# A change to a kernel

A Trainium2 kernel in Tile. Each change is traced through the code before it is run; then its result is given, and at the end why.

## The inputs

From the reference program:

~~~python
D_MODEL = 1024
BATCH = 1
SEQ = 256
DEPTH = 2
MIX_WIDTH = 2 * D_MODEL
RET_WIDTH = MIX_WIDTH // 4
SSD_WIDTH = MIX_WIDTH // 2
FOX_WIDTH = MIX_WIDTH // 4
RET_HEAD_DIM = 128
RET_HEADS = RET_WIDTH // RET_HEAD_DIM
SSD_HEAD_DIM = 64
SSD_HEADS = SSD_WIDTH // SSD_HEAD_DIM
SSD_GROUPS = 2
SSD_STATE = 128
CONV_K = 4
CONV_DIM = SSD_WIDTH + 2 * SSD_GROUPS * SSD_STATE
FOX_HEAD_DIM = 64
FOX_HEADS = FOX_WIDTH // FOX_HEAD_DIM
CHUNK = 128
Q_BLOCK = 128
ROPE_BASE = 10000.0
EPS = 1e-6
IN_SIZES = (RET_WIDTH, RET_WIDTH, RET_WIDTH, RET_WIDTH,
            CONV_DIM, SSD_HEADS, SSD_WIDTH,
            FOX_WIDTH, FOX_WIDTH, FOX_WIDTH, FOX_WIDTH,
            FOX_HEADS)
N_IN = sum(IN_SIZES)
IN_OFFSETS = tuple(int(v) for v in np.cumsum(IN_SIZES)[:-1])
GRID_W = 64
CTX_LEN = 256
CONV_DIM_2 = 512
CONV_K_2 = 31
MLSTM_HEADS = 4
MLSTM_DIM = 1024
MLSTM_HEAD_DIM = MLSTM_DIM // MLSTM_HEADS
MLSTM_CHUNK = 64
M_INIT = -1e30
ATTN_HEADS = 8
ATTN_KV_HEADS = 2
def setup_inputs(seed=0):
    out = dict(first_inputs(seed))
    for name, value in second_inputs(seed + 1).items():
        if name != "x":
            out[name + "_2"] = value
    return out
def setup_inputs(seed=0):
    import zlib
    import numpy as np
    out = dict(_drawn_inputs(seed))
    spreads = {}
    factors = {'norm_g': 5.324,
     'conv_b': 6.723,
     'd_skip': 9.439,
     'ssd_norm_g': 8.0,
     'b_forget': 3.666,
     'norm1_w_2': 7.552,
     'norm2_w_2': 6.51,
     'branch_gate_b_2': 8.0,
     'conv_dw_b_2': 8.0,
     'conv_ln_w_2': 8.0,
     'conv_ln_b_2': 8.0,
     'mlstm_norm_w_2': 8.0,
     'q_norm_w_2': 8.0,
     'k_norm_w_2': 8.0,
     'ffn_conv_b_2': 7.051}
    for name, (base, spread) in spreads.items():
        noise = np.random.default_rng([zlib.crc32(name.encode()), seed]).standard_normal(out[name].shape)
        drawn = base * np.exp(spread * noise) if base else spread * noise
        out[name] = jnp.asarray(drawn.astype(out[name].dtype))
    for name, factor in factors.items():
        out[name] = (out[name] * factor).astype(out[name].dtype)
    return out
~~~

## The kernel

This version passes the check below. Parts that the changes do not touch are left out, as marked.

~~~python
import math
from collections import deque
from contextlib import ExitStack, contextmanager, nullcontext
import numpy as np
import concourse.bass as bass
import concourse.tile as tile
from concourse import mybir
F32 = mybir.dt.float32
FR = mybir.dt.float32r
I32 = mybir.dt.int32
AF = mybir.ActivationFunctionType
ALU = mybir.AluOpType
AX = mybir.AxisListType
PSUM = bass.MemoryType.PSUM
P = 128
KD = 8
SEQ = 256
EPS = 1e-6
NEG = -1e30
LOOKAHEAD = 2
FILLS = ((1, 1, 4), (1, 1, 5), (2, 0, 3), (2, 0, 10), (2, 0, 11), (2, 1, 4), (2, 1, 5), (2, 1, 10), (2, 1, 11))
ON_PE = FILLS + tuple((1, 0, r) for r in range(4))
ADA_AT = ((12, 69, 2.2), (75, 138, 4.5), (196, 238, 1.3), (246, 310, 1.8), (375, 410, 1.5))
EXTRA = (3, 72, 244, 423)
MM_FFN = ("mm", "mm", "aux")
ADA_PLATE = 0
MOD_LATE = 180
AH = (1, 3, 1)
SSD_LATE = 150
PUMP = (2, 2, 2, 2, 2)
ZFIRST = 4
SPREAD = 0
BEHIND = ((1, 3), (3, 3), (3, 3))
ADA_LATE = 500
S4_BUFS = 26
RAW_BUFS = 3
X_LATE = 100
SKEW = 3
GATE_LATE = 1000
GATE_AFTER = 16
RATES = ((2.4, 0.9, 4.5), (2.4, 0.9, 4.5))
LATE = 4000
O_RQ, O_RK, O_RV, O_RG, O_XBC, O_DT, O_Z = 0, 512, 1024, 1536, 2048, 3584, 3600
O_FQ, O_FK, O_FV, O_FG, O_F = 4624, 5136, 5648, 6160, 6672
O_CU, O_MQ, O_MK, O_MV, O_MO, O_MG = 0, 1024, 2048, 3072, 4096, 5120
O_AQ, O_AK, O_AV, O_BG = 5136, 5648, 5776, 5904
D_FF = 2816
NFT = D_FF // P
FF_PHASES = ((0, 6), (6, 6), (12, 5), (17, 5))
FF_ORDER = (("up", 0), ("up", 1), ("down", 0), ("up", 2), ("down", 1), ("up", 3), ("down", 2), ("down", 3))
def _full(kt, r0=0):
    return ((r0, kt * P),)
def _plan1(l):
    s = []
    def f(c0, n=1):
        for i in range(n):
            s.append(("w_in", l, _full(8), ((c0 + P * i, P),)))
    def t(c0, n=1):
        for i in range(n):
            for half in range(2):
                s.append(("w_in", l, _full(4, 512 * half), ((c0 + 256 * i, 256),)))
    f(O_XBC + 1024, 4)
    s.append(("w_in", l, _full(8), ((O_DT, 16), (-1, 16), (O_F, 8), (-1, 88))))
    for n in range(8):
        f(O_XBC + P * n)
        f((O_FQ, O_FK)[n // 4] + P * (n % 4))
    t(O_FV, 2)
    t(O_RQ, 2)
    t(O_RK, 2)
    t(O_RV, 2)
    f(O_Z, ZFIRST)
# ... lines 72 to 79 left out
def _plan2(l):
# ... lines 81 to 105 left out
    def branch(b, name, rows, together=True):
        outs = [(name, l, rows, ((P * n, P),)) for n in range(8)]
# ... lines 108 to 143 left out
                        s.append((name, l, None, ((512 * r + P * q, P),)))
    return s
WPLAN = _plan1(0) + _plan1(1) + _plan2(0) + _plan2(1)
N_PLAN1 = len(_plan1(0) + _plan1(1))
APLAN = _ada_plan()
def _width(spec):
    if spec[2] is None:
        return 1024
    return sum(n for _, n in spec[2]) // P * sum(n for _, n in spec[3])
W_TOTAL = P * sum(_width(s) for s in WPLAN)
A_TOTAL = P * sum(_width(s) for s in APLAN)
def _pack(plan, total, inputs):
    out = np.empty(total, np.float32)
    o = 0
    for name, l, rows, cols in plan:
        w = inputs[name][l]
        if rows is None:
            out[o:o + P * 1024] = w[:, cols[0][0]:cols[0][0] + P].T.reshape(-1)
            o += P * 1024
            continue
        nr, ncol = sum(n for _, n in rows), sum(n for _, n in cols)
        dst = out[o:o + nr * ncol].reshape(P, nr // P, ncol).transpose(1, 0, 2)
        r = 0
        buf = np.empty((nr, ncol), np.float32)
        for r0, rn in rows:
            c = 0
            for c0, cn in cols:
                if c0 < 0:
                    buf[r:r + rn, c:c + cn] = 0.0
                else:
                    buf[r:r + rn, c:c + cn] = w[r0:r0 + rn, c0:c0 + cn]
                c += cn
            r += rn
        dst[...] = buf.reshape(nr // P, P, ncol)
        o += nr * ncol
    assert o == total
    return out
def _layout(*groups):
    lay, widths = {}, []
    for g, items in enumerate(groups):
        o = 0
        for name, n in items:
            lay[name] = (g, o, n)
            o += n
# ... lines 188 to 198 stand in the diff
    def put(name, a):
        g, o, n = VLAY[name]
        assert a.shape == (P, n), (name, a.shape, n)
        v[g][:, o:o + n] = a
    def col(a):
        return a.reshape(-1, P).T
    def cols(a):
        return np.concatenate([col(r) for r in a], axis=1)
    put("final_g", col(i["final_g"]))
    put("c3", np.stack([col(i["c"][0]), col(i["c_2"][0]), col(i["c_ctx_2"])], axis=2).reshape(P, 24))
    for l in range(2):
        put(f"norm_g{l}", col(i["norm_g"][l]))
        put(f"b_ada{l}", col(i["b_ada"][l]))
        put(f"conv_w{l}", cols(i["conv_w"][l]))
        put(f"conv_b{l}", col(i["conv_b"][l]))
        put(f"dskip{l}", col(np.repeat(i["d_skip"][l], 64)))
        put(f"ssd_g{l}", col(i["ssd_norm_g"][l]))
        b = np.zeros((P, 1), np.float32)
        b[0:16, 0] = i["dt_bias"][l]
        b[32:40, 0] = i["b_forget"][l]
        put(f"dtf_b{l}", b)
        b = np.zeros((P, 1), np.float32)
        b[0:16, 0] = i["a_log"][l]
        put(f"a_log{l}", b)
        put(f"ada_b2{l}", col(i["ada_b_2"][l]))
        put(f"norm12{l}", col(i["norm1_w_2"][l]))
        put(f"norm22{l}", col(i["norm2_w_2"][l]))
        put(f"bg_b2{l}", col(i["branch_gate_b_2"][l]))
        put(f"dw_w2{l}", cols(i["conv_dw_w_2"][l]))
        put(f"dw_b2{l}", col(i["conv_dw_b_2"][l]))
        put(f"ln_w2{l}", col(i["conv_ln_w_2"][l]))
        put(f"ln_b2{l}", col(i["conv_ln_b_2"][l]))
        b = np.zeros((P, 1), np.float32)
        for g in range(4):
            for j in range(4):
                b[32 * g + 4 * j:32 * g + 4 * j + 4, 0] = i["mlstm_gate_b_2"][l][4 * g:4 * g + 4]
        put(f"mg_b2{l}", b)
        put(f"m_norm2{l}", col(i["mlstm_norm_w_2"][l]))
        put(f"qn2{l}", np.broadcast_to(i["q_norm_w_2"][l], (P, 64)))
        put(f"kn2{l}", np.broadcast_to(i["k_norm_w_2"][l], (P, 64)))
# ... lines 239 to 244 stand in the diff
    (("rc", 128), ("rs", 128), ("mf", 128), ("mb", 128)),
    (("jm", 512),))
def _pack_const():
    c = [np.zeros((P, n)) for n in NC]
    def put(name, a):
        g, o, n = CLAY[name]
        c[g][:, o:o + n] = a
    j = np.arange(P)[:, None]
    i = np.arange(P)[None, :]
    put("ident", np.eye(P))
    r = np.arange(64)[None, :]
    put("ident2", (j % 64 == r).astype(np.float64))
    tri = (i >= j).astype(np.float64)
    put("cbmask", np.concatenate([tri, np.ones((P, P)), tri], axis=1) * 0.25)
    put("foxmask", np.where(i <= j, 0.0, NEG))
    s = np.ones((P, 1))
    s[32:64] = -1.0
    put("sgn", s)
    s = np.zeros((P, 1))
    s[32:64] = 1.0
    put("carry", s)
    put("freq", np.broadcast_to((10000.0 ** (-np.arange(64) / 64.0)).astype(np.float32), (P, 64)))
    lg = np.log1p(-2.0 ** (-5.0 - np.arange(4)))
    d = []
    for h in range(4):
        for off in (0, P):
            df = i + off - j
            d.append(np.where(df >= 0, np.exp(lg[h] * np.maximum(df, 0)), 0.0) * 128.0 ** -0.5)
    put("decay", np.concatenate(d, axis=1))
    inv = (10000.0 ** (-np.arange(16) / 16.0)).astype(np.float32)
    pos = np.arange(SEQ)
    ang = np.concatenate([(pos // 64)[:, None].astype(np.float32) * inv, (pos % 64)[:, None].astype(np.float32) * inv], axis=1)
    cos, sin = np.cos(ang.astype(np.float64)), np.sin(ang.astype(np.float64))
    cc = np.concatenate([cos, cos], axis=1).reshape(2, P, 64)
    ss = np.concatenate([-sin, sin], axis=1).reshape(2, P, 64)
    put("rc", cc.transpose(1, 0, 2).reshape(P, 128))
    put("rs", ss.transpose(1, 0, 2).reshape(P, 128))
    put("mf", np.where(i >= j, 0.0, NEG))
    put("mb", np.where(i <= j, 0.0, NEG))
    t = np.arange(512)
    jm = np.zeros((P, 512))
    order_b = (1, 0, 3, 2)
    for jt in range(4):
        for h in range(4):
# ... lines 289 to 292 left out
class Kern:
    def __init__(self, ctx, tc, wall, aall, vec, cst, xT, ctxT, pos, out, opts):
        self.ctx, self.tc, self.nc = ctx, tc, tc.nc
        self.wall, self.aall = wall, aall
        self.xT_d, self.ctxT_d, self.pos_d, self.out_d = xT, ctxT, pos, out
        self.opts = opts
        nc = self.nc
        pool = lambda name, bufs, **kw: ctx.enter_context(tc.tile_pool(name=name, bufs=bufs, **kw))
        self.cp = pool("const", 1)
        self.wp = pool("w", 3)
# ... lines 303 to 329 left out
        self.xc = None
    def load_group(self, pool, g, only=None):
        for what, store, widths, src in (("vec", self.vec, NV, self.vec_d), ("cst", self.cst, NC, self.cst_d)):
# ... lines 333 to 335 left out
            self.nc.sync.dma_start(out=store[g], in_=src[g])
# ... lines 337 to 354 left out
    def dumpx(self, name):
        if self.opts.get("dump") and name in self.opts["dump"]:
            d = self.nc.dram_tensor("dump_" + name, (P, KD, 512), F32, kind="ExternalOutput").ap()
            for k in range(KD):
                for sg in range(2):
                    if sg or self.xc:
# ... lines 361 to 370 left out
    def add(self, out, a, b):
        self.tt(out, a, b, ALU.add)
# ... lines 373 to 381 left out
    def act(self, out, a, f, scale=1.0, bias=0.0, accum=None):
        kw = {} if accum is None else {"accum_out": accum}
        self.nc.scalar.activation(out, a, f, bias=bias, scale=scale, **kw)
    def split(self, hi, lo, src):
        self.act(hi, src, AF.Copy)
        self.sub(lo, src, hi.bitcast(F32))
    def _fetch(self):
# ... lines 389 to 391 left out
        raw = self.wp.tile([P, 1024], F32, tag="raw", name="raw" + nm, bufs=RAW_BUFS)
# ... lines 393 to 397 left out
        else:
            hi = self.wp.tile([P, 1024], FR, tag="hi", name="hi" + nm)
            lo = self.wp.tile([P, 1024], FR, tag="lo", name="lo" + nm)
# ... lines 401 to 436 left out
    def fill(self, tags, after=None):
        if self.adaq_head() in FILLS:
            with self.tc.issue_after((after or self.last_mm).ins):
                self.ada_round(*self.adaq.popleft(), first=tags)
    def adaq_head(self):
        return self.adaq[0] if self.adaq else None
    def ada_until(self, which, l, r):
        while self.adaq and self.adaq[0] <= (which, l, r):
            self.ada_some()
# ... lines 446 to 487 left out
    def stat_rows(self, acc, T, scale, eps, tag="rstd", pt="tr"):
# ... lines 489 to 493 left out
        self.ts(v, ps[:, :nt], scale, ALU.mult, eps, ALU.add)
# ... lines 495 to 500 left out
    def squares(self, pool, src, T, gs=(None,)):
        accs = [self.tmp(pool, T, "acc") for _ in gs]
        for k, x in enumerate(src):
            for acc, g in zip(accs, gs):
                sq = self.tmp(pool, T, "sq") if k else acc
                self.act(sq, x, AF.Square, scale=1.0 if g is None else g[k])
                if k:
                    self.add(acc, acc, sq)
        return accs
    def tmp(self, pool, T, tag):
        self.tcount += 1
        if pool is self.b1:
            return pool.tile([P, T], F32, tag=tag, name=f"{tag}{self.tcount}", bufs=3 if tag == "modt" else 2)
        return self.t2(T, {"acc": "tA", "sq": "th", "modt": "tB"}[tag])
    def rms_bcast(self, pool, src, nk, T, mean_n, eps, pt="tr", between=None):
        r = self.stat_rows(self.squares(pool, src, T)[0], T, 1.0 / mean_n, eps, pt=pt)
# ... lines 517 to 519 left out
    def setup_ada(self):
# ... lines 521 to 524 left out
        c3 = self.v("c3")
        self.act(t, c3, AF.Tanh, scale=0.5)
        self.ts(t, t, 0.5, ALU.mult, 0.5, ALU.add)
        self.mul(self.cT[:, :, 0:3], t.rearrange("p (k c) -> p k c", c=3), c3.rearrange("p (k c) -> p k c", c=3))
    def ada_round(self, which, l, r, first=None):
        nc = self.nc
        nm = f"ada{which}{l}_{r}"
# ... lines 532 to 534 left out
        for q in range(4):
# ... lines 536 to 538 left out
            if q % m == 0:
# ... lines 540 to 543 left out
                else:
                    both = self.wp.tile([P, 1, 1024], F32, tag="ada", name=f"{nm}_{q}", bufs=2)
# ... lines 546 to 561 left out
        b = self.v(("b_ada%d" if which == 1 else "ada_b2%d") % l, 4 * r, 4)
# ... lines 563 to 569 left out
    def ada_step(self):
# ... lines 571 to 573 left out
        nm = f"ada{which}{l}_{r}"
# ... lines 575 to 579 left out
        raw = self.wp.tile([P, 1024], F32, tag="ada", name=f"{nm}_{q}", bufs=2)
# ... lines 581 to 584 left out
        b = self.v(("b_ada%d" if which == 1 else "ada_b2%d") % l, 4 * r, 4)
        with self.prio(ADA_LATE), self.tc.issue_after(self.last_lo.ins):
            for i, m in enumerate(mods):
                out = raw
                if i + 1 < which:
                    pool, tag = (self.late, "junk") if self.late else (self.b1, "cb10")
# ... lines 591 to 607 left out
    def modulate(self, pool, segs, dst):
        A = []
        for (src, t0, n, g, sc, sh, rb) in segs:
# ... lines 611 to 614 left out
        for k in range(KD):
            for a, (src, t0, n, g, sc, sh, rb) in zip(A, segs):
                t = self.tmp(pool, n, "modt")
                self.stt(t, src[k], a[:, k:k + 1], rb, ALU.mult, ALU.mult)
# ... lines 619 to 621 left out
    def softplus(self, z, tmp):
        a, e, s2, p = tmp
        self.stt(a, z, -1.0, z, ALU.mult, ALU.max)
        self.act(e, a, AF.Exp, scale=-1.0)
# ... lines 626 to 637 left out
    def rotary_tables(self):
# ... lines 639 to 643 left out
        mk = lambda s: self.b1.tile([P, 2, 64], F32, tag="rot_" + s, name="rot_" + s, bufs=1)
        ang, n, r = mk("ang"), mk("n"), mk("r")
        self.rcos = self.b1.tile([P, 2, 2, 64], F32, tag="rcos", name="rcos", bufs=1)
        self.rsin = self.b1.tile([P, 2, 2, 64], F32, tag="rsin", name="rsin", bufs=1)
# ... lines 648 to 654 left out
        c3 = 2 * math.pi - c1 - c2
        self.stt(r, n, -c1, ang, ALU.mult, ALU.add)
        self.stt(r, n, -c2, r, ALU.mult, ALU.add)
        self.stt(r, n, -c3, r, ALU.mult, ALU.add)
# ... lines 659 to 666 left out
    def bt(self, shape, tag, dt=F32, bufs=None):
        self.tcount += 1
        return self.b1.tile(shape, dt, tag=tag, name=f"{tag}_{self.tcount}", **({} if bufs is None else {"bufs": bufs}))
    def conv4(self, l, ps, n, dst):
# ... lines 671 to 673 left out
        self.act(y, ps, AF.Identity, scale=w[:, 36 + n:37 + n], bias=self.v(f"conv_b{l}", n))
# ... lines 675 to 677 left out
        self.act(th, y, AF.Tanh, scale=0.5)
        self.stt(dst, th, 1.0, y, ALU.add, ALU.mult)
    def layer1(self, l):
# ... lines 681 to 683 left out
        if l:
            self.fill(("qk_ret", "qk_fox"))
        rb = self.rms_bcast(self.b1, [x[:, k] for k in range(KD)], KD, T, 1024.0, EPS, "aux",
                            (lambda: self.fill(("h_hi", "h_lo"))) if l else None)
        hi = self.bt([P, KD, 256], "h_hi", FR, 1)
        lo = self.bt([P, KD, 256], "h_lo", FR, 1)
# ... lines 690 to 692 left out
        else:
            self.ada_until(1, l, 3)
            mod = self.mods[1, l][0]
            self.modulate(self.b1, [([x[:, k] for k in range(KD)], 0, 256, self.v(f"norm_g{l}"), mod[:, 8:16], mod[:, 0:8], rb)], h)
# ... lines 697 to 710 left out
        xs = self.bt([P, 8, 256], "xs", F32, 1)
        xdt = self.bt([P, 2, 1024], "xdt", F32, 1)
        yd = self.bt([P, 8, 256], "yd", F32, 1)
        def mk_xdt(n4, t):
            pt = self.ps("tr")
            for i in range(4):
                nc.tensor.transpose(pt[:, P * i:P * i + P], xs[:, 4 * n4 + i, P * t:P * t + P], self.ident)
            self.mul(xdt[:, t, 512 * n4:512 * n4 + 512].rearrange("p (h c) -> p h c", c=64),
                     pt.rearrange("p (h c) -> p h c", c=64),
                     self.RT[:, t, 64 + 8 * n4:72 + 8 * n4].unsqueeze(2).to_broadcast([P, 8, 64]))
        fqk = self.bt([P, 2, 4, 256], "qk_fox", F32, 1)
        fqk = [fqk[:, 0], fqk[:, 1]]
        for n in range(8):
            self.conv4(l, self.proj_f("w_in", h, 0, T), n, xs[:, n])
            if n % 4 == 3:
                for t in range(2):
                    self.bg.append(lambda n4=n // 4, t=t: mk_xdt(n4, t))
                for p in range(4 * (n // 4), 4 * (n // 4) + 4):
                    self.bg.append(lambda p=p: self.ssd_pair(l, p, cbm, xs, xdt, yd))
# ... lines 730 to 741 left out
        qk = self.bt([P, 2, 4, 256], "qk_ret", F32, 1)
# ... lines 743 to 757 left out
        def ssd_gate(n):
# ... lines 759 to 761 left out
            self.act(th, pt, AF.Tanh, scale=0.5)
            self.stt(z2, th, 1.0, pt, ALU.add, ALU.mult)
            self.mul(yd[:, n], yd[:, n], z2)
# ... lines 765 to 768 left out
        fl = (self.bt([P, 8, 256], "qk_ret", FR, 1), self.bt([P, 8, 256], "qk_fox", FR, 1))
        for n in range(4):
# ... lines 771 to 773 left out
            self.act(th, pt, AF.Tanh, scale=0.5)
            self.stt(z2, th, 1.0, pt, ALU.add, ALU.mult)
            self.stt(z2, fo[:, n], 0.5, z2, ALU.mult, ALU.mult)
            self.split(fl[0][:, 4 + n], fl[1][:, 4 + n], z2)
        rr = self.rsqrt(self.ret_var(rss), 8, "ret_r")
        for n in range(2):
            pt = self.proj_t("w_in", h, (0, 1))[0]
            self.ret_gate(pt, ro, rr, n, fl)
        for n in range(ZFIRST, 8):
            ssd_gate(n)
        sl = (self.bt([P, 8, 256], "xs", FR, 1), self.bt([P, 8, 256], "xdt", FR, 1))
        with self.prio(SSD_LATE):
            self.ssd_norm(l, yd, sl)
        self.ada_until(1, l, 5)
        if l == 1:
            self.context_rows()
        for act in (fl, sl):
            for n in range(8):
                pt = self.proj_f("w_out", self.pairs(*act, 8), 0, T)
                self.stt(x[:, n], pt, mod[:, 16 + n:17 + n], x[:, n], ALU.mult, ALU.add)
    def first_norm(self, rb, h):
        x = self.x1
        xr = self.bt([P, KD, 256], "qk_fox", F32, 1)
        for k in range(KD):
            self.mul(xr[:, k], x[:, k], rb)
        a = self.ncpool.tile([P, 8], F32, tag="modA", name="modA_first")
        g = self.v("norm_g0")
        for half in range(2):
            for r in FIRST_ROUNDS[2 * half:2 * half + 2]:
                self.adaq.popleft()
                if r != FIRST_ROUNDS[0]:
                    self.ada_round(1, 0, r, first=self.first_tags())
                if r == FIRST_ROUNDS[SPREAD]:
                    for f in self.spread(1, self.b1):
                        f()
            if half == 0:
                for _ in range(3):
                    self._fetch()
            mod = self.mods[1, 0][0]
            c = slice(4 * half, 4 * half + 4)
            self.stt(a[:, c], mod[:, 8 + 4 * half:12 + 4 * half], 1.0, g[:, c], ALU.add, ALU.mult)
            for k in range(4 * half, 4 * half + 4):
                ak, sh = a[:, k:k + 1], mod[:, k:k + 1]
                self.act(h[k][0], xr[:, k], AF.Identity, scale=ak, bias=sh)
                self.ts(xr[:, k], xr[:, k], ak, ALU.mult, sh, ALU.add)
                self.sub(h[k][1], xr[:, k], h[k][0].bitcast(F32))
        self.load_group(self.b1, 1, "cst")
# ... lines 821 to 827 stand in the diff
        sg, cr = self.c("sgn"), self.c("carry")
        b = self.ncpool.tile([P, 4], F32, tag="dtf_b", name=f"dtf_b{l}")
        self.mul(b[:, 0:1], self.v(f"dtf_b{l}"), sg)
        self.act(b[:, 1:2], self.v(f"a_log{l}"), AF.Exp)
        self.ts(b[:, 1:2], b[:, 1:2], -1.0, ALU.mult)
        z = self.bt([P, 256], "dtf_z", bufs=1)
        self.act(z, ps, AF.Identity, scale=sg, bias=b[:, 0:1])
        sp = self.softplus(z, [self.bt([P, 256], f"sp{i}", bufs=1) for i in range(4)])
        RR = self.bt([P, 256], "RR", bufs=1)
        al = self.bt([P, 256], "dtf_al", bufs=1)
        self.ts(al[0:64], sp[0:64], b[0:64, 1:2], ALU.mult)
        nc.vector.tensor_copy(RR[64:128], sp[0:64])
        nc.vector.tensor_tensor_scan(RR[0:64, 0:P], self.ones[0:64, 0:P], al[0:64, 0:P], 0.0, op0=ALU.mult, op1=ALU.add)
        self.mul(b[0:64, 2:3], RR[0:64, P - 1:P], cr[0:64])
        nc.vector.tensor_tensor_scan(RR[0:64, P:256], self.ones[0:64, 0:P], al[0:64, P:256], b[0:64, 2:3],
                                     op0=ALU.mult, op1=ALU.add)
        self.RT = self.bt([P, 2, P], "RT", bufs=1)
        pt = self.ps("tr")
        for t in range(2):
            nc.tensor.transpose(pt[:, P * t:P * t + P], RR[:, P * t:P * t + P], self.ident)
        self.act(self.RT, pt[:, 0:256].rearrange("p (t c) -> p t c", t=2), AF.Copy)
        pl = self.ps("tr")
        nc.tensor.matmul(pl[:, 0:P], RR[:, P - 1:P].to_broadcast([P, P]), self.ident, start=True, stop=True)
        self.offb = self.bt([P, 16], "offb", bufs=1)
        self.sub(self.offb, pl[:, 0:16], self.RT[:, 0, 0:16])
        self.RHL = self.bt([P, 256], "RHL", FR, 1)
        self.act(self.RHL[0:64], RR[0:64], AF.Copy)
        self.sub(self.RHL[64:128], RR[0:64], self.RHL[0:64].bitcast(F32))
        self.FHL = self.bt([P, 256], "FHL", FR, 1)
        self.ts(self.FHL, self.RHL.bitcast(F32), 8.0, ALU.mult)
    def sel(self, r):
        return self.id2[:, r:r + 1].to_broadcast([P, P])
    def ssd_pair(self, l, p, cbm, xs, xdt, yd):
        nc = self.nc
        g = p // 4
        pr = self.ps("aux")
        prv = pr.rearrange("p (h t) -> p h t", h=2)
        E = self.bt([P, 2, 384], "ssd_E", bufs=2)
        for hh in range(2):
            h = 2 * p + hh
            nc.tensor.matmul(prv[:, hh], self.sel(h), self.RHL, start=True, stop=True)
            for t in range(2):
                self.ts(E[:, hh, 256 * t:256 * t + P], prv[:, hh, P * t:P * t + P], self.RT[:, t, h:h + 1], ALU.subtract,
                        0.0, ALU.min)
# ... lines 872 to 876 left out
        py = self.ps("aux")
        for t, (o0, e0) in enumerate(((0, 0), (P, 256))):
            for hh in range(2):
                c0 = P * p + 64 * hh
                nc.tensor.matmul(py[64 * hh:64 * hh + 64, o0:256], xdt[:, t, c0:c0 + 64], E[:, hh, e0:e0 + 256 - o0],
                                 start=t == 0, stop=t == 1)
        self.stt(yd[:, p], xs[:, p], self.v(f"dskip{l}", p), py[:, 0:256], ALU.mult, ALU.add)
    def ssd_norm(self, l, yd, sl):
        rb = self.rms_bcast(self.b1, [yd[:, k] for k in range(8)], 8, 256, 1024.0, 16.0 * EPS)
        for k in range(8):
            t = self.bt([P, 256], "modt")
            self.stt(t, yd[:, k], self.v(f"ssd_g{l}", k), rb, ALU.mult, ALU.mult)
            self.split(sl[0][:, k], sl[1][:, k], t)
    def ret_rope(self, pt, dstT, n):
        nc = self.nc
        o = self.bt([P, 2, 256], "rope_o", bufs=2)
        for t in range(2):
            u = pt[:, 256 * t:256 * t + 256].rearrange("p (h s d) -> p h s d", h=2, s=2)
            ov = o[:, t].rearrange("p (h s d) -> p h s d", h=2, s=2)
            tmp = self.bt([P, 256], "modt", bufs=3)
            tv = tmp.rearrange("p (h s d) -> p h s d", h=2, s=2)
# ... lines 898 to 900 left out
            self.add(o[:, t], o[:, t], tmp)
# ... lines 902 to 906 left out
    def ret_head(self, h, qk, rv, ro, rss):
# ... lines 908 to 922 left out
        for t in range(2):
            j = self.bt([P, P], "ret_j", bufs=2)
            self.act(j, ro[:, t, c], AF.Square, accum=rss[:, 4 * t + h:4 * t + h + 1])
# ... lines 926 to 929 left out
    def ret_gate(self, pt, ro, rr, n, fl):
        nc = self.nc
        gt = self.bt([P, 512], "rg", bufs=2)
        self.act(gt, pt, AF.Tanh, scale=0.5)
# ... lines 934 to 946 left out
        self.act(hi, pv, AF.Copy, scale=0.5)
        self.stt(lo, pv, 0.5, hi.bitcast(F32), ALU.mult, ALU.subtract)
    def fox_pair(self, p, fqk, fv, fo):
        nc = self.nc
        pT = self.bt([P, 2, 384], "fox_pT", bufs=2)
        for hh in range(2):
            h = 2 * p + hh
            rows = slice(64 * hh, 64 * hh + 64)
            q, k = fqk[0][rows, p], fqk[1][rows, p]
# ... lines 956 to 970 left out
            for t in range(2):
                o = pl[:, P * t:P * t + P + P * t]
                self.act(e[:, P * t:P * t + P + P * t], o, AF.Exp, scale=0.125, bias=sm[:, 2 + t:3 + t], accum=sm[:, 4 + t:5 + t])
            nc.vector.reciprocal(sm[:, 6:8], sm[:, 4:6])
            for t in range(2):
                ev = e[:, P * t:P * t + P + P * t]
                self.act(ev, ev, AF.Copy, scale=sm[:, 6 + t:7 + t])
# ... lines 978 to 990 left out
        n = int(np.prod(shape[1:]))
        assert shape[0] == P and n <= 1032
        t = self.b2.tile([P, 1032], dt, tag="s4", name=f"{name}_{self.tcount}", bufs=S4_BUFS)
        if n < 1032:
            self.nc.gpsimd.memset(t[:, 1031:1032].bitcast(F32), 0.0)
        t = t[:, :n]
        if len(shape) == 3:
            t = t.rearrange("p (a b) -> p a b", a=shape[1])
        elif len(shape) == 4:
            t = t.rearrange("p (a b c) -> p a b c", a=shape[1], b=shape[2])
        return t
    def hl(self, n, name, T=512):
        out = []
        for k in range(n):
            if T == 512:
                t = self.s4([P, 2, T], FR, f"{name}{k}")
                out.append((t[:, 0], t[:, 1]))
            else:
                half = self.halves.pop(name, None)
                if half is None:
                    t = self.s4([P, 4, T], FR, f"{name}{k}")
                    half, self.halves[name] = (t[:, 0], t[:, 1]), (t[:, 2], t[:, 3])
                out.append(half)
        return out
    def t2(self, T, tag, bufs=2):
        self.tcount += 1
        t = self.b2.tile([P, 512], F32, tag=tag, name=f"{tag}_{self.tcount}", bufs=bufs)[:, :T]
        self.nc.gpsimd.memset(t[:, 0:1], 0.0)
        return t
    def seg_norm(self, l, which, s, h, t0):
        src = self.x_view(s)
        rb = self.rms_bcast(self.b2, src, KD, 256, 1024.0, EPS, "aux")
        with self.prio(0 if s else MOD_LATE):
            self.seg_modulate(l, which, s, h, t0, src, self.v(f"norm{which + 1}2{l}"), rb)
    def seg_modulate(self, l, which, s, h, t0, src, g, rb):
        o = 24 * which
        m = self.mods[2, l][1 - s]
        self.modulate(self.b2, [(src, t0, 256, g, m[:, o + 8:o + 16], m[:, o:o + 8], rb)], h)
    def x_view(self, s):
        return self.xx if s else self.xc
    def residual(self, l, n, s, ps, which):
        g = self.mods[2, l][1 - s][:, 24 * which + 16 + n:24 * which + 17 + n]
        x = self.x_view(s)[n]
        self.stt(x, ps, g, x, ALU.mult, ALU.add)
# ... lines 1035 to 1044 stand in the diff
        self.mm3(ps[:, t], w, [(a[:, t], b[:, t]) for a, b in act])
    def to_residual(self, l, name, act, segs, which, last, after):
        full = len(segs) == 2
        T0 = 256 * segs[0]
        skew = SKEW if full and last else 0
        for n in range(8 - skew):
            ps = self.proj_f(name, act, 0, 256 * len(segs))
            for s in segs:
                self.residual(l, n, s, ps[:, 256 * s - T0:256 * s - T0 + 256], which)
        ws = [self.strip(name, (skew - 1 - i) * AH[1]) for i in range(skew)]
        ps = [self.mm_bank() for _ in range(skew)]
        mm = self.last_mm
        for s in segs:
            for i in range(skew):
                self.seg_mm(ps[i], ws[i], act, s)
                mm = self.last_mm
                self.residual(l, 8 - skew + i, s, ps[i][:, 256 * s:256 * s + 256], which)
            if last and after is not None:
                after(s)
        if last and after is not None:
            for _ in range(2):
                self.fill("s4", mm)
    def layer2(self, l, h):
        nc = self.nc
        full = l == 0
        T0, T = (0, 512) if full else (256, 256)
        segs = (0, 1) if full else (1,)
        kvw = [self.strip("w_in_2", (2 - i) * AH[2]) for i in range(2)]
        gw = self.strip("w_in_2", 0)
        kvp = [self.mm_bank() for _ in range(2)]
        gp = self.mm_bank()
        for s in range(2):
            for half in range(2):
                for i in range(2):
                    t = slice(256 * s + P * i, 256 * s + P * i + P)
                    a = [(x[:, t], y[:, t]) for x, y in h[4 * half:4 * half + 4]]
                    self.mm3(kvp[s][:, 256 * i:256 * i + 256], a, kvw[half], first=half == 0 and i == 0,
                             last=half == 1 and i == 1)
            self.seg_mm(gp, gw, h, s)
        row = self.gates(l, gp)
        at = self.attn_keys(l, kvp)
        small = self.b2.tile([P, 64], F32, tag="b2_small", name=f"b2s{l}", bufs=2)
        hb, cb2, lnh = small[:, 0:24], small[:, 24:28], small[:, 28:36]
        self.ts(hb, self.v(f"bg_b2{l}"), 0.5, ALU.mult)
# ... lines 1089 to 1097 left out
        for n in range(4):
# ... lines 1099 to 1103 left out
            self.act(th, pg, AF.Tanh, scale=0.5)
# ... lines 1105 to 1129 left out
        for n in range(8):
# ... lines 1131 to 1134 left out
            self.act(fin[n][0], ths[n], AF.Copy, scale=0.5)
            self.stt(fin[n][1], ths[n], 0.5, fin[n][0].bitcast(F32), ALU.mult, ALU.subtract)
        self.ada_until(2, l, 9)
        if full:
            self.xc = self.load_rows(self.ctxT_d, "ctx")
        self.xx = self.load_rows(self.xd, "x")
# ... lines 1141 to 1144 left out
    def gate(self, h, T0, T, hb, b, n, th):
        self.act(th, self.proj_f("w_in_2", h, T0, T), AF.Tanh, scale=0.5, bias=hb[:, 8 * b + n:8 * b + n + 1])
# ... lines 1147 to 1156 left out
    def conv_pieces(self, l, glu, T, cb2, lnh):
# ... lines 1158 to 1160 left out
        def tap(n, k):
            if k == 0:
# ... lines 1163 to 1165 left out
                self.act(st["y", n], glu[n][:, :, 0:256], AF.Identity, scale=w[:, n:n + 1], bias=cb2[:, n:n + 1])
# ... lines 1167 to 1180 left out
        def ln_rest(part):
            y = st["yl"]
            if part == 0:
                acc = self.t2(T, "tA")
                self.act(acc, y[0], AF.Square)
                for n in (1, 2, 3):
                    q = self.t2(T, "tA")
                    self.act(q, y[n], AF.Square)
# ... lines 1189 to 1191 left out
            for n in (0, 1) if part == 0 else (2, 3):
# ... lines 1193 to 1196 left out
                self.act(th, y[n], AF.Tanh, scale=lnh[:, n:n + 1], bias=lnh[:, 4 + n:5 + n])
# ... lines 1198 to 1200 left out
                self.act(hi, th, AF.Copy, scale=0.5)
                self.stt(lo, th, 0.5, hi.bitcast(F32), ALU.mult, ALU.subtract)
        return taps, [ln_mean, lambda: ln_rest(0), lambda: ln_rest(1)]
    def attn_keys(self, l, kvp):
# ... lines 1205 to 1227 left out
        for e in range(2):
            src = pt[64 * e:64 * e + 64]
            for r in (slice(0, 64), slice(64, 128)):
                self.act(kh[r, e], src, AF.Copy)
                self.sub(kl[r, e], src, kh[r, e].bitcast(F32))
        return {"kh": kh, "kl": kl, "v": kv, "tab": tab}
    def head_squares(self, src, dst):
        nt, c = src.shape[1], src.shape[2]
        sq = self.t2(nt * c, "th")
        self.act(sq.rearrange("p (t c) -> p t c", t=nt), src, AF.Square)
        self.nc.vector.tensor_reduce(dst, sq.rearrange("p (g d) -> p g d", d=64), axis=AX.X, op=ALU.add)
    def rope(self, l, tab, src, tok, which, nh, rcol):
        a = src.rearrange("p (g d) -> p g d", d=64)
        if tok >= 2:
            tmp = self.t2(64 * nh, "th")
            tb = tab[:, tok - 2, which]
            sw = src.rearrange("p (g s d) -> p g s d", s=2, d=32)[:, :, ::-1]
            self.mul(tmp.rearrange("p (g s d) -> p g s d", s=2, d=32), sw,
                     tb[:, 1].rearrange("p (s d) -> p s d", s=2).unsqueeze(1).to_broadcast([P, nh, 2, 32]))
            self.mul(a, a, tb[:, 0:1].to_broadcast([P, nh, 64]))
            self.add(src, src, tmp)
# ... lines 1249 to 1269 left out
    def attn_pieces(self, l, at, full, T0, T):
# ... lines 1271 to 1273 left out
        def queries(p):
# ... lines 1275 to 1278 left out
            for e in range(2):
                src = pt[64 * e:64 * e + 64, :T]
                self.act(q[0:64, e], src, AF.Copy)
                self.sub(q[64:128, e], src, q[0:64, e].bitcast(F32))
        def pair(p, seg, t):
# ... lines 1284 to 1298 left out
            for e in range(2):
                self.act(exs[e], pls[e], AF.Exp, scale=0.125, bias=sm[:, 2 + e:3 + e], accum=sm[:, 4 + e:5 + e])
# ... lines 1301 to 1337 left out
    def gate_chain(self, l, t3, z):
# ... lines 1339 to 1353 left out
        def scan(out, d0, d1, init, o0, o1, rows):
            if rows == 0:
# ... lines 1356 to 1363 left out
        for rows in (0, 1):
            scan(A, one, lm, 0.0, ALU.mult, ALU.add, rows)
            scan(m, lf, li, NEG, ALU.add, ALU.max, rows)
# ... lines 1367 to 1383 left out
    def head_proj(self, l, hd, h, T0, T, mo):
# ... lines 1385 to 1392 left out
        ctx = {"q": q, "k": k}
        w, rest = self.head_pieces(l, hd, ctx, T0, T, mo)
        self.bg.extend(w)
        pss = self.proj_t("w_in_2", h, (0, 1, 2, 3))
        v = ctx["v"] = self.s4([P, 4, 258], F32, "v")
# ... lines 1398 to 1401 left out
        sg = ctx["sg"] = self.s4([P, len(tiles), 256], F32, "sg")
        for i, p in enumerate(pss):
            self.act(sg[:, 2 * i:2 * i + 2], p.rearrange("p (t c) -> p t c", t=2), AF.Tanh, scale=0.5)
        self.ts(sg, sg, 0.5, ALU.mult, 0.5, ALU.add)
        self.bg.extend(rest)
    def head_pieces(self, l, hd, head, T0, T, mo):
# ... lines 1408 to 1463 left out
        def rows(i):
# ... lines 1465 to 1472 left out
                    nc.tensor.matmul(po, st["P"][d, j, i], head["v"][:, j], start=n == 0, stop=n == len(js) - 1)
# ... lines 1474 to 1482 left out
            self.act(j, ho, AF.Square, accum=s[:, 16 + i:17 + i])
        def finish():
# ... lines 1485 to 1490 left out
            for f in range(2):
# ... lines 1492 to 1496 left out
                self.act(hi, pt, AF.Copy, scale=w)
                self.stt(lo, pt, w, hi.bitcast(F32), ALU.mult, ALU.subtract)
                mo.append((hi, lo))
        return [lambda j=j: weights(j) for j in range(4)], [lambda i=i: rows(i) for i in range(i0, 4)] + [finish]
    def ffn(self, l, h, segs, T0, T):
# ... lines 1502 to 1505 left out
        def conv3(ps, n, tag):
            y = self.t2(T, tag)
            self.act(y, ps, AF.Identity, scale=w[:, 44 + n:45 + n], bias=b[:, n:n + 1])
# ... lines 1509 to 1526 left out
        for kind, ph in FF_ORDER:
            n0, nn = FF_PHASES[ph]
            if kind == "up":
                f[ph] = []
                for n in range(n0, n0 + nn):
                    a = conv3(next(ups), n, "tA")
                    g = conv3(next(ups), NFT + n, "tB")
                    th = self.t2(T, "th")
                    self.act(th, g, AF.Tanh, scale=0.5)
                    self.stt(g, th, 1.0, g, ALU.add, ALU.mult)
                    self.mul(a, a, g)
                    (hi, lo), = self.hl(1, "f", T)
                    self.act(hi, a, AF.Copy, scale=0.5)
                    self.stt(lo, a, 0.5, hi.bitcast(F32), ALU.mult, ALU.subtract)
                    f[ph].append((hi, lo))
                self.halves.clear()
            else:
                last = ph == len(FF_PHASES) - 1
                if ph == 0:
                    self.ada_until(2, l, 11)
                after = None
                if last and l == 0:
                    self.ada_until(2, 1, 3)
                    hn = self.hl(8, "h")
                    after = lambda sg: self.seg_norm(1, 0, sg, hn, 256 * sg)
                self.to_residual(l, "ffn_w_down_2", f[ph], segs, 1, last, after)
        self.dumpx(f"x2_{l}")
        for n in range(8):
            self.nc.sync.dma_start(out=(self.out_d if l else self.xd)[:, n], in_=self.xx[n])
        self.xc = self.xx = None
        self.mm_tags = ("mm",)
        return hn
    def run(self):
        nc, tc = self.nc, self.tc
        self.nid2 = self.cp.tile([P, 64], FR, tag="nid2", name="nid2")
        self.ts(self.nid2, self.c("ident2"), -1.0, ALU.mult)
        self.dp = self.ctx.enter_context(tc.tile_pool(name="dram", bufs=1, space=bass.MemoryType.DRAM))
        self.xd = self.dp.tile([P, KD, 256], F32, tag="xd", name="xd")
        self.setup_ada()
        with tc.tile_pool(name="xp", bufs=1, side="right") as xp:
            self.x1 = xp.tile([P, KD, 256], F32, tag="x1", name="x1")
            with tc.tile_pool(name="b1", bufs=3) as self.b1:
                self.ftag = -2
                self.ada_round(1, 0, FIRST_ROUNDS[0], first=self.first_tags())
                nc.sync.dma_start(out=self.x1, in_=self.xT_d)
# ... lines 1572 to 1586 stand in the diff
    def context_rows(self):
        c = self.bt([P, KD, 256], "h_lo", F32, 1)
        self.nc.sync.dma_start(out=c, in_=self.ctxT_d)
        acc, = self.squares(self.b1, [c[:, k] for k in range(KD)], 256)
        self.crow = self.stat_rows(acc, 256, 1.0 / 1024.0, EPS, tag="crow")
    def handover_rows(self):
        x = self.x1
# ... lines 1594 to 1601 stand in the diff
                self.last_mm = self.nc.tensor.matmul(ps[:, 2 * i + t:2 * i + t + 1], acc[:, P * t:P * t + P],
                                                     self.ones[:, 0:1], start=True, stop=True)
        v = self.ncpool.tile([P, 64], F32, tag="st_v", name="st_hand")
        self.ts(v[:, 0:4], ps[:, 0:4], 1.0 / 1024.0, ALU.mult)
# ... lines 1606 to 1614 stand in the diff
        x = [self.x1[:, k] for k in range(KD)]
        self.seg_modulate(0, 0, 1, h, 256, x, g, rb[:, 256:512])
        for k in range(KD):
            self.stt(x[k], x[k], self.fg[:, k:k + 1], rb[:, 0:256], ALU.mult, ALU.mult)
            self.nc.sync.dma_start(out=self.xd[:, k], in_=x[k])
def _pack_inputs(i):
    tok = lambda a: a.reshape(SEQ, KD, P).transpose(2, 1, 0)
    return {
        "wall": _pack(WPLAN, W_TOTAL, i),
        "aall": _pack(APLAN, A_TOTAL, i),
        **{f"vec{g}": a for g, a in enumerate(_pack_vec(i))},
        **{f"cst{g}": a for g, a in enumerate(_pack_const())},
        "xT": np.ascontiguousarray(tok(i["x"][0])),
        "ctxT": np.ascontiguousarray(tok(i["ctx_2"][0])),
        "pos": np.ascontiguousarray(i["positions"].reshape(2, P).T),
    }
def build(tc, a, out, opts):
    with ExitStack() as ctx:
        Kern(ctx, tc, a["wall"], a["aall"], [a[f"vec{g}"] for g in range(3)], [a[f"cst{g}"] for g in range(4)], a["xT"], a["ctxT"], a["pos"], out, opts).run()
def kernel(**inputs):
    import concourse.bacc as _bacc
    from concourse.bass_utils import run_bass_kernel_spmd as _run
    nc = _bacc.Bacc("TRN2", target_bir_lowering=False, num_devices=1)
    arrays = _pack_inputs({k: np.asarray(a) for k, a in inputs.items()})
    aps = {n: nc.dram_tensor(n, a.shape, mybir.dt.from_np(a.dtype), kind="ExternalInput").ap() for n, a in arrays.items()}
    out = nc.dram_tensor("out_0_dram", (P, KD, SEQ), F32, kind="ExternalOutput").ap()
    with tile.TileContext(nc) as tc:
        build(tc, aps, out, {})
    r = _run(nc, [arrays], core_ids=[0])
    return r.results[0]["out_0_dram"].transpose(2, 1, 0).reshape(1, SEQ, KD * P)
~~~

## The check

Each version is built for the chip and then run in the instruction-level simulator with its race detector on. The run must end, and the outputs must be finite and agree with the reference within bounds. A version can fail by a data race, a semaphore race, a deadlock, NaN or inf, wrong values, a read of memory that it has not written, or a refusal by the build. The simulator fills memory that was never written with NaN and refuses most reads of bytes that still belong to an earlier tile. Tile gives a tile its slot at its first write; tiles of one tag take their slots in the order in which the code first writes them, while other ready work may be reordered; a deadlock over slots is found when the kernel is built.

## Change 1, to the kernel above

~~~diff
--- before.py
+++ after.py
@@ -188,11 +188,11 @@
         widths.append(o)
     return lay, widths
 VLAY, NV = _layout(
-    [("c3", 24), ("final_g", 8)] + [(f"b_ada{l}", 24) for l in range(2)] + [(f"ada_b2{l}", 48) for l in range(2)],
+    [("c3", 24), ("final_g", 8), ("norm120", 8)] + [(f"b_ada{l}", 24) for l in range(2)] + [(f"ada_b2{l}", 48) for l in range(2)],
     [(f"{name}{l}", n) for l in range(2) for name, n in (
         ("norm_g", 8), ("conv_w", 48), ("conv_b", 12), ("dskip", 8), ("ssd_g", 8), ("dtf_b", 1), ("a_log", 1))],
-    [(f"{name}2{l}", n) for l in range(2) for name, n in (
-        ("norm1", 8), ("norm2", 8), ("bg_b", 24), ("dw_w", 124), ("dw_b", 4), ("ln_w", 4), ("ln_b", 4), ("mg_b", 1),
+    [("norm121", 8)] + [(f"{name}2{l}", n) for l in range(2) for name, n in (
+         ("norm2", 8), ("bg_b", 24), ("dw_w", 124), ("dw_b", 4), ("ln_w", 4), ("ln_b", 4), ("mg_b", 1),
         ("m_norm", 8), ("qn", 64), ("kn", 64), ("ff_w", 132), ("ff_b", 44))])
 def _pack_vec(i):
     v = [np.zeros((P, n), np.float32) for n in NV]
@@ -239,6 +239,8 @@
         put(f"ff_w2{l}", cols(i["ffn_conv_w_2"][l]))
         put(f"ff_b2{l}", col(i["ffn_conv_b_2"][l]))
     return v
+FIRST_TAGS = ("yd", "qk_ret", "xs", "xdt")
+HAND_TAGS = None
 CLAY, NC = _layout(
     (("ident", 128), ("ident2", 64)),
     (("cbmask", 384), ("foxmask", 128), ("sgn", 1), ("carry", 1), ("freq", 64), ("decay", 1024)),
@@ -821,7 +823,7 @@
         self.rotary_tables()
     def first_tags(self):
         self.ftag = (self.ftag + 2) % 4
-        tags = ("xs", "xdt", "yd", "qk_ret")
+        tags = FIRST_TAGS
         return tags[self.ftag], tags[self.ftag + 1]
     def dtf(self, l, ps):
         nc = self.nc
@@ -1035,10 +1037,10 @@
     def rows(self, name):
         ts = [self.s4([P, 4, 256], F32, f"{name}{p}") for p in range(2)]
         return ts, [t[:, k] for t in ts for k in range(4)]
-    def load_rows(self, src, name):
+    def load_rows(self, src, name, queue=None):
         ts, views = self.rows(name)
         for p, t in enumerate(ts):
-            self.nc.sync.dma_start(out=t, in_=src[:, 4 * p:4 * p + 4])
+            (queue or self.nc.sync).dma_start(out=t, in_=src[:, 4 * p:4 * p + 4])
         return views
     def seg_mm(self, ps, w, act, s):
         t = slice(256 * s, 256 * s + 256)
@@ -1572,15 +1574,14 @@
                 self.load_group(self.b1, 1, "vec")
                 for l in range(2):
                     self.layer1(l)
-                rows = self.handover_rows()
-                self.ada_until(2, 0, 3)
+                self.ada_until(2, 0, 2)
             self.b2 = self.ctx.enter_context(tc.tile_pool(name="b2", bufs=3, reuse_waits="tile"))
-            self.xc = self.load_rows(self.ctxT_d, "ctx")
+            self.xc = self.load_rows(self.ctxT_d, "ctx", nc.gpsimd)
             self.load_group(self.b2, 2)
             self.o512 = self.b2.tile([P, P], F32, tag="o512", name="o512", bufs=1)
             nc.vector.memset(self.o512, 1.0 / 512.0)
             h = self.hl(8, "h")
-            self.handover(rows, h)
+            self.handover(h)
         with tc.tile_pool(name="late", bufs=1, side="right") as self.late:
             for l in range(2):
                 h = self.layer2(l, h)
@@ -1594,8 +1595,16 @@
         xs = [x[:, k] for k in range(KD)]
         g = [self.v("final_g", k) for k in range(KD)]
         self.fg = self.v("final_g")
-        accs = self.squares(self.b1, xs, 256, (None, g))
-        self.fill(("qk_ret", "qk_fox"))
+        tmp = self.wp.tile([P, 4, 256], F32, tag="ada", name="hand_sq", bufs=2)
+        accs = [tmp[:, 0], tmp[:, 1]]
+        for k in range(KD):
+            for i in range(2):
+                sq = tmp[:, 2 + i] if k else accs[i]
+                self.act(sq, xs[k], AF.Square, scale=g[k] if i else 1.0)
+                if k:
+                    self.add(accs[i], accs[i], sq)
+        if HAND_TAGS != ():
+            self.fill(HAND_TAGS)
         ps = self.ps("aux")
         for i, acc in enumerate(accs):
             for t in range(2):
@@ -1606,9 +1615,10 @@
         self.ts(v[:, 0:2], v[:, 0:2], EPS, ALU.add)
         self.stt(v[:, 2:4], v[:, 0:2], EPS, v[:, 2:4], ALU.mult, ALU.add)
         return self.rsqrt(v[:, 0:4], 4, "hand")
-    def handover(self, rows, h):
+    def handover(self, h):
         self.seg_modulate(0, 0, 0, h, 0, self.xc, self.v("norm120"), self.bcast_cols(self.crow, 256))
         self.xc = None
+        rows = self.handover_rows()
         rb = self.bcast_cols(rows, 512, "aux")
         g = self.ncpool.tile([P, 8], F32, tag="hand_g", name="hand_g", bufs=1)
         self.mul(g, self.fg, self.v("norm120"))
~~~

### Trace

1. The diff, hunk by hunk.
 - `VLAY`: `norm120` (8 columns) moves to vector group 0. `norm121` stays in group 2, listed first.
 - `FIRST_TAGS = ("yd", "qk_ret", "xs", "xdt")` and `HAND_TAGS = None` are new. `first_tags` takes the new order.
 - `load_rows` gains `queue`. The context load is now issued from `nc.gpsimd`.
 - `run`: `handover_rows()` leaves the b1 scope, and `ada_until(2, 0, 3)` becomes `ada_until(2, 0, 2)`.
 - `handover_rows`: the sums of squares go into one `wp` tile of tag "ada" (`hand_sq`, [P, 4, 256]). The fill is called with tags None.
 - `handover`: `handover_rows()` now runs after the context half's `seg_modulate`.

2. Vector layout. Do the names still match? `put(f"norm12{l}", ...)` gives `norm120` and `norm121`, and both are keys. The comprehension `f"{name}2{l}"` now begins at `norm2`, giving `norm220` and `norm221`, which match `put(f"norm22{l}", ...)`. Offsets come from `_layout`, so the shift in group 0 also reaches `b_ada` and `ada_b2`. Group 0 grows by 32 bytes per partition and group 2 shrinks by the same. `norm120` is read in `handover`, and group 0 already has to be on chip for `self.v("c3")` in `setup_ada`. The names resolve.

3. First tags. `ftag` starts at -2. Call one gives index 0: `yd`, `qk_ret`. Call two gives index 2: `xs`, `xdt`. Calls three and four repeat these. `xs` and `yd` are [P, 8, 256], `xdt` is [P, 2, 1024] and `qk_ret` is [P, 2, 4, 256], each 8192 bytes per partition with one buffer. The same four tags hold the same sizes, and their layer 1 tiles are written later in the code. The order changes but the capacity does not.

4. The context load on the other queue. `ctxT_d` is a plain F32 load into F32 `s4` tiles. The Trainium skill's page on DMA puts plain loads issued from GpSimd on the software generator, which is legal. Issuing them there does not order them against anything, but the readers in `seg_modulate` name the same tiles, so Tile places the waits. `s4` with n = 1024 also memsets column 1031 on gpsimd, which the load does not touch.

5. Lifetimes of the moved `handover_rows`. It reads `self.x1`, from pool `xp`, and the call to `self.handover(h)` is inside the `with ... xp` block. `self.fg` is set inside it before `self.mul(g, self.fg, ...)`. `tmp` now comes from `wp`, not from b1, which is closed by then. For k = 0, `sq = accs[i]` writes quarters 0 and 1. For k = 1 to 7, `tmp[:, 2 + i]` is written and then added. Every quarter is written before it is read. Each is 256 columns, and the matmuls take `acc[:, P * t:P * t + P]` for t = 0, 1, which is in range. The scale operand `g[k]` is [P, 1]. These operands hold up.

6. Could `hand_sq` jam the two "ada" slots? It holds one slot until the four small matmuls after the fill. The fill's round makes "ada" tiles with `bufs=2`, so it has the other slot. The hand matmuls need only `acc`, `self.ones` and an "aux" bank; no printed line makes them wait on the fill. The number of "aux" banks and some lines of `ada_round` are left out, so this stays a possibility without a shown cycle.

7. Which round does the fill perform? Layer 1 with l = 1 calls `fill` twice, matching `(1, 1, 4)` and `(1, 1, 5)` in `FILLS`. The next entry of `FILLS` is `(2, 0, 3)`, and the next fill site is the one in `handover_rows`. `ada_until(2, 0, 2)` stops once the head exceeds `(2, 0, 2)`, so `(2, 0, 3)` can be left at the head, and `fill(None)` then pops it and runs `ada_round(2, 0, 3)`. No printed line after `ada_until(2, 0, 2)` runs round 3 earlier.

8. What does round 3 write? `ada_round` takes its bias as `self.v(..., 4 * r, 4)`, so round r makes modulation columns 4r to 4r + 3. Second-stack modulation has 48 columns, hence 12 rounds. Elsewhere this agrees: `ada_until(1, l, 3)` comes before reads of `mod[:, 8:16]` and `mod[:, 0:8]`; `ada_until(2, 1, 3)` comes before `seg_norm(1, 0, ...)`; `ada_until(2, l, 9)` comes after the branches and before the second norm, whose columns are 24 to 39. Round 3 therefore makes columns 12 to 15, for both conditionings.

9. Who reads columns 12 to 15 first? The first statement of `handover` is `self.seg_modulate(0, 0, 0, h, 0, self.xc, ...)`. There `o = 0`, `m = self.mods[2, 0][1]`, and the operands are `m[:, 8:16]` and `m[:, 0:8]`. The scale slice 8:16 spans round 2 (8 to 11) and round 3 (12 to 15). In `modulate` the per-segment coefficient `a` is used as `a[:, k:k + 1]` for all k from 0 to 7, so k = 4 to 7 depend on 12 to 15.

10. Order before and after. Before, `handover_rows()` with its fill, then `ada_until(2, 0, 3)`, both preceded `handover`, so round 3 was traced ahead of the read. After, the sequence is `ada_until(2, 0, 2)`, loads, `seg_modulate(0, 0, 0, ...)`, and only then `handover_rows()` with the fill of round 3. Could Tile still put the write first? Dependencies follow code order: a read ahead of a write of the same bytes becomes a write-after-read, so round 3 is held behind the read. Tile cannot repair this order.

11. Could an omitted line have drained `(2, 0, 3)` earlier, for instance paced `ada_step` work? Those lines are left out. Yet the old `ada_until(2, 0, 3)` after the fill, together with `(2, 0, 3)` in `FILLS`, shows that this round belongs to this fill. The second `seg_modulate`, for s = 1, comes after the fill and is in order.

12. Weighing. The certain fault on the printed order is that the context half's modulation reads scale columns 12 to 15 of `mods[2, 0][1]` before any instruction has written them. Those bytes are memory never written, NaN-filled in the simulator, and the coefficients for k = 4 to 7 need them. The slot jam of step 6 is only possible. The forecast is a failure by a read of unwritten memory, with NaN as the close alternative label.

Verdict before the run: it reads memory that it has not written, or goes out of bounds (chance of passing: 10 in 100).

### Result

The version read memory that it had not written, or went out of bounds.

~~~text
RuntimeError: Attempt to read data for sbuf tensor mod201_3964 (id: 518) accessed memory that's partially uninitialized
~~~

## Why change 1 failed

Another version passed the same check. Against the failing version (the hunks that bear on the fault; 3 others are left out):

~~~diff
--- before.py
+++ after.py
@@ -1574,14 +1574,15 @@
                 self.load_group(self.b1, 1, "vec")
                 for l in range(2):
                     self.layer1(l)
-                self.ada_until(2, 0, 2)
+                rows = self.handover_rows()
+                self.ada_until(2, 0, 3)
             self.b2 = self.ctx.enter_context(tc.tile_pool(name="b2", bufs=3, reuse_waits="tile"))
             self.xc = self.load_rows(self.ctxT_d, "ctx", nc.gpsimd)
             self.load_group(self.b2, 2)
             self.o512 = self.b2.tile([P, P], F32, tag="o512", name="o512", bufs=1)
             nc.vector.memset(self.o512, 1.0 / 512.0)
             h = self.hl(8, "h")
-            self.handover(h)
+            self.handover(rows, h)
         with tc.tile_pool(name="late", bufs=1, side="right") as self.late:
             for l in range(2):
                 h = self.layer2(l, h)
@@ -1615,10 +1608,9 @@
         self.ts(v[:, 0:2], v[:, 0:2], EPS, ALU.add)
         self.stt(v[:, 2:4], v[:, 0:2], EPS, v[:, 2:4], ALU.mult, ALU.add)
         return self.rsqrt(v[:, 0:4], 4, "hand")
-    def handover(self, h):
+    def handover(self, rows, h):
         self.seg_modulate(0, 0, 0, h, 0, self.xc, self.v("norm120"), self.bcast_cols(self.crow, 256))
         self.xc = None
-        rows = self.handover_rows()
         rb = self.bcast_cols(rows, 512, "aux")
         g = self.ncpool.tile([P, 8], F32, tag="hand_g", name="hand_g", bufs=1)
         self.mul(g, self.fg, self.v("norm120"))
~~~

The message names `mod201_3964`, likely the tile behind `self.mods[2, 0][1]`. The failing version drains the queue only with `self.ada_until(2, 0, 2)`. Its loop runs while `self.adaq[0] <= (which, l, r)`, so it stops with (2, 0, 3) at the head. Round r makes columns 4r to 4r + 3, so 12 to 15 are still unwritten. `handover` then calls `self.seg_modulate(0, 0, 0, ...)`, which takes `m[:, o + 8:o + 16]` with o = 0, columns 8 to 15. Columns 8 to 11 exist and 12 to 15 do not, hence "partially uninitialized". The fill that runs round 3 sits in `handover_rows()`, called only afterwards.

The deciding rule is Tile's: it tracks dependencies in traced order, so a write traced later cannot serve an earlier read. The omitted body of `modulate` presumably makes the read.

The repair puts `rows = self.handover_rows()` and `self.ada_until(2, 0, 3)` before the handover. That cures the fault, as in the original kernel, where those two lines already stood there. The other printed lines only pass `rows` into `handover` and drop the later call; the three hunks left out are not shown.

On a chip, not run, the same code would use stale bytes as scales for k = 4 to 7, so results would be wrong; the NaN fill belongs to the simulator only.

The trace in hindsight. Steps 7 to 10 decided it: `ada_until(2, 0, 2)` leaves (2, 0, 3), and columns 8 to 15 need it. The message confirms this: the tile is partly, not wholly, unwritten. Recounted: 48 columns over 4 per round give 12 rounds; eight columns of F32 are 32 bytes; 8 × 256 × 4 is 8192 bytes; four small matmuls.

Step 11 inferred, without the omitted lines, that nothing else runs round 3; the result settles that. Step 6 left a jam over the "ada" slots open because lines of `ada_round` are omitted; the result settles it, since a deadlock over slots is found when the kernel is built, and this version, with its `hand_sq` tile, was built and ran as far as the bad read. Step 9 took the read of the scale slice from call arguments, the body being partly omitted.

To carry over. When a call that also runs a round from a work queue is moved later, or a drain bound is lowered, list which columns each queue round writes and check that every reader traced before the new position needs none of the undrained rounds.
